# A change to a kernel

A Trainium2 kernel in raw Bass. Each change is traced through the code before it is run; then its result is given, and at the end why.

## The inputs

From the reference program:

~~~python
D_MODEL = 1024
BATCH = 1
SEQ = 256
DEPTH = 2
N_MIXERS = 4
D_FF = 2816
N_MOD = 9
EPS = 1e-6
Q_BLOCK = 128
GRID_W = 64
POOL_WINDOWS = (2, 4, 8, 16)
N_POOL = len(POOL_WINDOWS)
POOL_GROUP = D_MODEL // N_POOL
DIFF_HEADS = 8
DIFF_HEAD_DIM = D_MODEL // DIFF_HEADS // 2
DIFF_V_DIM = 2 * DIFF_HEAD_DIM
ROPE_THETA = 500000.0
ROT_DIM = DIFF_HEAD_DIM // 4
GQA_HEADS = 8
GQA_KV_HEADS = 2
GQA_HEAD_DIM = D_MODEL // GQA_HEADS
GQA_GROUP = GQA_HEADS // GQA_KV_HEADS
GQA_Q_DIM = GQA_HEADS * GQA_HEAD_DIM
GQA_KV_DIM = GQA_KV_HEADS * GQA_HEAD_DIM
AXIAL_THETA = 10000.0
AXIAL_DIM = GQA_HEAD_DIM // 2
CONV_WIDTH = 3
DEPTH_2 = 1
A_HEADS = 8
A_HEAD_DIM = 64
A_WIDTH = A_HEADS * A_HEAD_DIM
MOBA_BLOCK = 256
MOBA_TOPK = 3
MOBA_QCHUNK = 32
ROPE_THETA_2 = 10000.0
B_HEADS = 4
B_HEAD_DIM = 128
B_WIDTH = B_HEADS * B_HEAD_DIM
MLSTM_CHUNK = 64
CONV_WIDTH_2 = 4
D_FF_2 = ((8 * D_MODEL + 3 * 256 - 1) // (3 * 256)) * 256
NORM_EPS = 1e-6
IN_WIDTH = sum(IN_SIZES)
def setup_inputs(seed=0):
    out = dict(first_inputs(seed))
    for name, value in second_inputs(seed + 1).items():
        if name != "x":
            out[name + "_2"] = value
    return out
def setup_inputs(seed=0):
    import zlib
    import numpy as np
    out = dict(_drawn_inputs(seed))
    spreads = {}
    factors = {'norm_mix_g_2': 5.071,
     'b_igate_2': 200.0,
     'mlstm_norm_g_2': 23.625,
     'norm_ffn_g_2': 11.063,
     'norm_final_g_2': 21.585}
    for name, (base, spread) in spreads.items():
        noise = np.random.default_rng([zlib.crc32(name.encode()), seed]).standard_normal(out[name].shape)
        drawn = base * np.exp(spread * noise) if base else spread * noise
        out[name] = __import__('jax').numpy.asarray(drawn.astype(out[name].dtype))
    for name, factor in factors.items():
        out[name] = (out[name] * factor).astype(out[name].dtype)
    return out
~~~

## The kernel

This version passes the check below. Parts that the changes do not touch are left out, as marked.

~~~python
import math
from collections import namedtuple
from contextlib import ExitStack
import numpy as np
import concourse.bass as bass
from concourse import mybir
F32 = mybir.dt.float32
F32R = mybir.dt.float32r
ALU = mybir.AluOpType
ACT = mybir.ActivationFunctionType
AX = mybir.AxisListType
P = 128
D = 1024
S = 256
TB = S // P
KT = D // P
# ... lines 17 to 26 left out
A, B, T, M = 4, 5, 6, 7
# ... lines 28 to 37 left out
    def __init__(self, first, i=None, per=0):
        self.first, self.i, self.per = first, i, per
        self.at = first if i is None else i * per + first
# ... lines 41 to 48 left out
    def next(self, name):
        n = self.n.get(name, 0)
        self.n[name] = n + 1
        if self.i is None:
            return Nth(n)
        return Nth(n, self.i, self.per[name])
    def seen(self, name):
        n = self.n.get(name, 0)
        return n if self.i is None else self.i * self.per[name] + n
# ... lines 58 to 99 left out
def build(nc, d, out):
    ctx = ExitStack()
    def sb(name, cols, dt=F32, parts=P):
        return ctx.enter_context(nc.sbuf_tensor(name, [parts, cols], dt))
    def sem(name):
        return ctx.enter_context(nc.semaphore(name))
    with ctx:
        ps = ctx.enter_context(nc.psum_tensor("ps", [P, 8, BLK], F32))
        raw = sb("raw", RAW * PIECE)
        whi = sb("whi", RING * PIECE, F32R)
        wlo = sb("wlo", RING * PIECE, F32R)
        xres = sb("xres", TB * D)
        nthi = sb("nthi", KT * S, F32R)
        ntlo = sb("ntlo", KT * S, F32R)
        xn = sb("xn", TB * D)
        gate = sb("gate", D)
        hthi = sb("hthi", 2 * 2 * S, F32R)
        htlo = sb("htlo", 2 * 2 * S, F32R)
        arena = sb("arena", 9984)
        ident = sb("ident", P)
        ones = sb("ones", P)
        cols = sb("cols", 120)
        modb = sb("modb", 2 * NMOD * KT)
        modc = sb("modc", 2 * NMOD * KT)
        scol = sb("scol", KT)
        warm = sb("warm", 2)
        cact = sb("cact", KT)
        ss = sb("ss", 2)
        ssg = sb("ssg", 2)
        rstd = sb("rstd", 2)
        rboth = sb("rboth", 2)
# ... lines 131 to 136 stand in the diff
        ntl = ntlo[:, :].rearrange("p (k s) -> p k s", k=KT)
        hth = hthi[:, :].rearrange("p (b k s) -> p b k s", b=2, k=2)
        htl = htlo[:, :].rearrange("p (b k s) -> p b k s", b=2, k=2)
        C_NORM, C_C, C_MIX, C_FFN, C_CONV, C_POOL, C_FINAL = 0, 48, 56, 64, 72, 104, 112
# ... lines 141 to 157 left out
        def halves(buf, at):
            return [buf[:, at + 4 * MCH * i:at + 4 * MCH * (i + 1)].rearrange("p (k n) -> p k n", k=4) for i in range(2)]
        mbuf = [mraw, halves(arena, 5120)]
        mfirst = [mraw, mraw, halves(arena, 5504), halves(arena, 5504)]
# ... lines 162 to 164 left out
        row = arena[:, 9984 - D:9984]
        ar = Arena()
        ar.at = 4 * MCH * 2 + MCH + TB * FFW
# ... lines 168 to 171 left out
        qkv = ar.take(TB * 3 * D).rearrange("p (t n) -> p t n", t=TB)
# ... lines 173 to 205 left out
        ar.at = rest
# ... lines 207 to 210 left out
        hb = xn[:, 0:D].rearrange("p (h t n) -> p h t n", h=HB, t=TB)
# ... lines 212 to 222 left out
        filled = {b: sem(f"filled{b}") for b in (A, B, T, M)}
        xt_done, xn_dve, xn_act = sem("xt_done"), sem("xn_dve"), sem("xn_act")
        drained = {b: sem(f"drained{b}") for b in (A, B, T, M)}
# ... lines 226 to 235 left out
        gate_used, csum_done = sem("gate_used"), sem("csum_done")
# ... lines 237 to 241 left out
        cols_copied = sem("cols_copied")
        row_landed, band_landed, attn_landed, mix_landed, late_landed = (
            sem("row_landed"), sem("band_landed"), sem("attn_landed"), sem("mix_landed"), sem("late_landed"))
# ... lines 245 to 250 stand in the diff
            sem("pcols_ready"), sem("pcol_ready"), sem("shift_landed"), sem("shift_ready"))
        band_v, band_s = sem("band_v"), sem("band_s")
        lam_prod, lam_exp = sem("lam_prod"), sem("lam_exp")
# ... lines 254 to 259 left out
        gated, gab_ready, pick_landed = sem("gated"), sem("gab_ready"), sem("pick_landed")
# ... lines 261 to 271 left out
        MOD_HEAD = [(0, 4), (0, 16), (1, 14), None, None]
        MOD_STEP = [((0, 5), (0, 6)), ((0, 17),), ((1, 7),), ((1, 16),), ()]
        MOD_LOOP = [(0, 7), (1, 0), (1, 8), None, None]
        MOD_TURN = [None, None, None, (1, 17), None]
# ... lines 276 to 278 left out
        TURNS = 3
# ... lines 280 to 287 left out
        START = {"ffn0": 0, "pool": 33, "ffn1": 34, "ffn2": 67, "qkv": 100, "wo": 112, "ffn3": 116, "in": 149,
# ... lines 289 to 314 left out
        def broadcast(row, n):
            return row.rearrange("(a n) -> a n", a=1).to_broadcast([P, n])
        @block.sync
        def _(sp):
# ... lines 319 to 380 left out
            sp.dma_start(ident[:, :], d["ident"]).then_inc(ident_landed, 16)
# ... lines 382 to 406 left out
            sp.dma_start(out[0, P:2 * P, BLK:D], xnt[:, 1, BLK:D]).then_inc(out_done, 16)
# ... lines 408 to 411 left out
        def _(pe):
# ... lines 413 to 418 left out
            def bank(b):
                f = n.next(b)
                if f.first:
                    pe.wait_ge(drained[b], f.at)
                return ps[:, b, :]
# ... lines 424 to 427 left out
            def turned(t, h, first):
# ... lines 429 to 458 left out
            def down_block(w, par, t, start, stop, halves=(0, 1)):
                wh, wl = w
                for h in halves:
                    for k in range(2):
                        mm = three(ps[:, 2 * t + h, :], hth[:, par, k, t * P:(t + 1) * P],
                                   htl[:, par, k, t * P:(t + 1) * P], wh[:, k, h, :], wl[:, k, h, :],
                                   start and k == 0, stop and k == 1)
                return mm
# ... lines 467 to 485 left out
            def turn_inner():
# ... lines 487 to 489 left out
                for k in range(2):
                    for t in range(TB):
                        mm = pe.transpose(o[:, (2 * k + t) * P:(2 * k + t + 1) * P],
                                          sil[:, t, k * P:(k + 1) * P], ident[:, :])
                mm.then_inc(filled[T], 1)
            def turn_one(j, b, into=T):
                pe.wait_ge(drained[b], n.seen(b))
                o = bank(into)
                for k in range(2):
                    mm = pe.transpose(o[:, k * P:(k + 1) * P], sil[:, j, k * P:(k + 1) * P], ident[:, :])
# ... lines 500 to 507 left out
            def turn_chunk():
# ... lines 509 to 511 left out
                for q in range(MCH // P):
                    mm = pe.transpose(o[:, q * P:(q + 1) * P], acc[:, q * P:(q + 1) * P], ident[:, :])
# ... lines 514 to 523 left out
                mm.then_inc(filled[M], 1)
            def turn_row(kept):
                o = bank(M)
# ... lines 527 to 535 stand in the diff
                    mm = pe.transpose(o[:, q * P:(q + 1) * P], cols_[:, 4 * h + q:4 * h + q + 1].to_broadcast([P, P]), ident[:, :])
                mm.then_inc(filled[b], 1)
            def turn_join(blocks=(0, 1)):
                for t in blocks:
                    j = n.next("join").at
                    if j < TB:
                        pe.wait_ge(rdiag_ready, j + 1)
                    for h in range(2):
                        if j >= TB:
                            pe.wait_ge(xs_ready, 2 * (j - TB) + h + 1)
                        for q in range(4):
                            o, c = ps[:, 2 * t + h, q * P:(q + 1) * P], slice((4 * h + q) * P, (4 * h + q + 1) * P)
                            if j >= TB:
                                mm = pe.transpose(o, xnt[:, t, c], ident[:, :])
# ... lines 550 to 552 left out
            def keep_awake(b, count):
                pe.wait_ge(drained[b], n.seen(b))
                for _ in range(count):
                    pe.transpose(ps[:, b, 0:P], ident[:, :], ident[:, :])
            def turn_half(src, t, h):
                b = TURNED[t][h]
                o = bank(b)
                for q in range(4):
                    mm = pe.transpose(o[:, q * P:(q + 1) * P], src[:, t, (4 * h + q) * P:(4 * h + q + 1) * P], ident[:, :])
                mm.then_inc(filled[b], 1)
            def ffn_head(f):
                first, s = n.next("turned").at, n.next("sums").at
                w0, w1 = [], []
                o = bank(A)
                for h in range(2):
                    w0.append(views())
                    turned(0, h, first)
# ... lines 570 to 596 left out
                down_block(d0, 0, 1, True, False).then_inc(w_used, 1)
# ... lines 598 to 600 left out
            def first_head():
# ... lines 602 to 640 left out
                down_block(d0, 0, 1, True, False).then_inc(w_used, 1)
            def ffn_steps(f):
                def step(par, between=None, middle=None, behind=None):
# ... lines 644 to 646 left out
                    down_block(w, 1 - par, 0, False, False)
                    if middle:
                        middle()
                    down_block(w, 1 - par, 1, False, False).then_inc(w_used, 1)
# ... lines 651 to 653 left out
                step(0, middle=turn_chunk if len(MOD_STEP[f]) == 2 else None,
                     behind=turn_chunk if MOD_STEP[f] and not MOD_LOOP[f] else None)
                c = 2 if MOD_LOOP[f] else 0
                turns = TURNS - bool(MOD_TURN[f])
                with pe.Fori(0, turns) as i:
                    n.enter(i, {"piece": 6, A: 2, B: 2, T: 2, **({M: c, "chunk": c} if c else {})})
                    for e in range(2):
                        step(1 - e, turn_chunk if MOD_LOOP[f] else None)
                    n.leave(turns)
                if MOD_TURN[f]:
                    step(1, behind=turn_chunk)
                    step(0)
            def ffn(f, gated):
# ... lines 667 to 671 left out
                ffn_steps(f)
                columns(turn_chunk if MOD_LOOP[f] else None)
                d8 = down_piece()
# ... lines 675 to 680 stand in the diff
                    w.append(views())
                    mm = block_half(o, 0, h, w[h])
# ... lines 683 to 701 stand in the diff
                o = bank(B)
                for h in range(2):
                    block_half(o, 1, h, w[h]).then_inc(w_used, 1)
                if f in (1, 2, 3):
                    turn_join((0,))
                down_block(d9, 1, 1, False, False, halves=(0,))
                turn_one(1, B)
                down_block(d9, 1, 1, False, False, halves=(1,)).then_inc(w_used, 1)
                pe.wait_ge(drained[T], n.seen(T))
                if f == 4:
                    down_block(d10, 0, 1, False, True, halves=(0,)).then_inc(last_half, 1)
                    down_block(d10, 0, 1, False, True, halves=(1,)).then_inc(w_used, 1)
                else:
                    down_block(d10, 0, 1, False, True).then_inc(w_used, 1)
            def pool():
                o = [bank(A), bank(B), bank(T), ps[:, 1, :]]
                for t in range(TB):
# ... lines 719 to 725 left out
                    if t == 0:
                        sum_chunk()
                        pe.wait_ge(pcol_ready, 1)
                        gate_row(pcol, 0, M)
                gate_row(pcol, 1, M)
# ... lines 731 to 879 left out
            def second_mix():
# ... lines 881 to 908 left out
                def turn_gates():
                    pe.wait_ge(gated, 1)
# ... lines 911 to 1080 left out
            pe.transpose(o[:, 256:328], brow[1][:, :], ident[0:72, 0:72]).then_inc(filled[A], 1)
# ... lines 1082 to 1099 left out
        def _(act):
            n = Tally()
            own = Chain(act, act_chain)
            def make_hi():
# ... lines 1104 to 1108 left out
                nc.scalar.activation(whi[:, s * PIECE:(s + 1) * PIECE], raw[:, r * PIECE:(r + 1) * PIECE],
                                     ACT.Copy).then_inc(w_hi, 1)
# ... lines 1111 to 1113 left out
            def pass_by(*banks):
                for b in banks:
                    n.next(b)
                    if b in (A, B):
                        n.next(f"filled {b}")
            def full(b):
                pass_by(b)
                act.wait_ge(filled[b], n.seen(f"filled {b}" if b in (A, B) else b))
                return ps[:, b, :]
# ... lines 1123 to 1135 left out
            def inner_hi(par):
                o = full(T)
                nc.scalar.activation(hthi[:, par * BLK:(par + 1) * BLK], o, ACT.Copy).then_inc(ht_hi, 1)
# ... lines 1139 to 1146 left out
            def gate_row(h, b, scale):
                o = full(b)
                nc.scalar.activation(gate[:, h * BLK:(h + 1) * BLK], o, ACT.Copy, scale=scale).then_inc(drained[b], 1)
# ... lines 1150 to 1164 left out
            def x_hi(t, j):
                for h in range(2):
                    act.wait_ge((xn_dve, xn_act)[h], 2 * j + t + 1)
                    nc.scalar.activation(nth[:, 4 * h:4 * h + 4, t * P:(t + 1) * P],
                                         xnt[:, t, h * BLK:(h + 1) * BLK].rearrange("p (k s) -> p k s", k=4),
                                         ACT.Copy).then_inc(nt_hi, 1)
            def gained_squares(t):
# ... lines 1172 to 1174 left out
                nc.scalar.activation(junk, xnt[:, t, :], ACT.Square, scale=D ** -0.5, accum_out=ssg[:, t:t + 1]).then_inc(zq_done, 1)
            def scaled_rows(t, two_norms=False):
# ... lines 1177 to 1182 left out
                for h in range(2):
                    c = slice(h * BLK, (h + 1) * BLK)
                    nc.scalar.activation(xnt[:, t, c], x[:, t, c], ACT.Copy, scale=r[:, t:t + 1]).then_inc(xs_ready, 1)
            def join(g_cols, shift, splits, tail=None, silu_at=None, gated=False):
                j = n.next("join").at
                squares(0)
                ahead = min(splits[0], 1)
                split(ahead)
                scaled_rows(0)
                split(splits[0] - ahead)
                if tail is not None:
                    gated_half(1, full_at(B, tail + 1))
                    second_half(0, j, g_cols, shift)
                    one_hi(0, 1)
                    x_hi(0, j)
                    split(splits[1])
                else:
                    split(splits[1])
                    second_half(0, j, g_cols, shift)
                    x_hi(0, j)
                split(splits[2])
                if silu_at is not None:
                    nc.scalar.activation(warm[:, silu_at:silu_at + 1], ident[:, 0:1], ACT.Silu)
                squares(1)
                split(splits[3])
                if gated:
                    gated_half(0, full(A))
                scaled_rows(1)
                return j
# ... lines 1212 to 1247 left out
            def scaled_tiles(k0, j):
                act.wait_ge(g_ready, j)
                g_cols, shift = scol, mod_cols(0, 0)
# ... lines 1251 to 1254 left out
            def half_hi(t, h):
                act.wait_ge((xn_dve, xn_act)[t], h + 1)
                nc.scalar.activation(nth[:, 4 * h:4 * h + 4, t * P:(t + 1) * P],
                                     xnt[:, t, h * BLK:(h + 1) * BLK].rearrange("p (k s) -> p k s", k=4), ACT.Copy).then_inc(nt_hi, 1)
# ... lines 1259 to 1298 left out
            def turned_half_hi(t, h, b):
                o = full(b)
                nc.scalar.activation(nth[:, 4 * h:4 * h + 4, t * P:(t + 1) * P],
                                     o.rearrange("p (k s) -> p k s", k=4), ACT.Copy).then_inc(nt_hi, 1)
# ... lines 1303 to 1308 left out
            def keep_row(dst):
                o = full(M)
                nc.scalar.activation(dst, o[0:1, :], ACT.Copy).then_inc(drained[M], 1)
                n.next(M)
            def ffn_steps(f):
                step(0, 0)
                skip_chunk(MOD_HEAD[f])
                for c in MOD_STEP[f]:
                    skip_chunk(c)
                c = 2 if MOD_LOOP[f] else 0
                turns = TURNS - bool(MOD_TURN[f])
                with act.Fori(0, turns) as i:
                    n.enter(i, {"piece": 6, A: 2, B: 2, T: 2, f"filled {A}": 2, **({M: c} if c else {})})
                    for e in range(2):
                        step(1 - e)
                        skip_chunk(MOD_LOOP[f])
                    n.leave(turns)
                if MOD_TURN[f]:
                    step(1)
                    skip_chunk(MOD_TURN[f])
                    step(0)
            def ffn(f, j, cols_, gated):
                if f == 0:
                    first_head()
                else:
                    ffn_head(f, j, *cols_)
                ffn_steps(f)
                split(3)
# ... lines 1337 to 1356 stand in the diff
                    act.wait_ge(pcols_ready, 1)
                    for k in range(KT):
                        nc.scalar.activation(mixed[:, k, :], mixed[:, k, :], ACT.Copy, scale=mod_cols(0, 3)[:, k:k + 1])\
                          .then_inc(shift_ready, 1)
                return START[f"ffn{f}"] + 29
            def scaled_band(t):
                act.wait_ge(rstd_done, TB + t + 1)
                nc.scalar.activation(band[:, 2:4, t, :], band[:, 2:4, t, :], ACT.Copy, scale=rstd[:, t:t + 1]).then_inc(band_s, 1)
            def pool():
                squares(0)
                split(2)
                gated_half(1, full_at(B, START["ffn0"] + 30))
# ... lines 1369 to 1374 left out
                pass_by(A, B, T)
                row = n.next("gate")
                act.wait_ge(gate_used, 2 * row.at)
                for g in range(4):
                    if g % 2 == 0:
                        gate_row(g // 2, M, 1.0)
                    act.wait_ge(pool_mixed, 2 * g + 2)
                    nc.scalar.activation(nth[:, 2 * g:2 * g + 2, :], mixed[:, 2 * g:2 * g + 2, :], ACT.Copy)\
                      .then_inc(pool_hi, 1)
                split(1)
            def diff_attention(j, g_cols, shift):
                def keep(b, t, o):
                    nc.scalar.activation(pair_of(t, 0), o.rearrange("p (g n) -> p g n", g=2), ACT.Copy).then_inc(drained[A], 1)
                def block(b):
                    act.wait_ge(qkv_full, b + 1)
                    o = ps[:, (b + 1) % 2, :]
                    if b < 3:
                        e = nc.scalar.activation(pair_of(0, b + 1), o.rearrange("p (g n) -> p g n", g=2), ACT.Copy)
# ... lines 1393 to 1395 left out
                def turned_qk(h):
                    o = full(T)
                    nc.scalar.activation(qkT[:, h % 2, 0:S], o[:, 0:S], ACT.Copy, scale=HD1 ** -0.5)
                    nc.scalar.activation(qkT[:, h % 2, S:2 * S], o[:, S:2 * S], ACT.Copy).then_inc(drained[T], 1)
# ... lines 1400 to 1411 left out
                def weights(h):
                    o = full(T)
                    if h == 4:
                        act.wait_ge(gate_used, 2 * n.seen("gate"))
                    nc.scalar.activation(avT_of[h].rearrange("p t k q -> p (t k q)"), o, ACT.Copy).then_inc(drained[T], 1)
# ... lines 1417 to 1429 left out
                for h in range(7):
# ... lines 1431 to 1438 left out
                    if h == 6:
                        for t in range(TB):
                            act.wait_ge(early_turned, t + 1)
                            nc.scalar.activation(nth[:, 0:4, t * P:(t + 1) * P],
                                                 ps[:, 2 * t + 1, :].rearrange("p (k s) -> p k s", k=4),
                                                 ACT.Copy).then_inc(nt_hi, 1)
# ... lines 1445 to 1456 left out
                act.wait_ge(gate_used, 2 * row.at)
# ... lines 1458 to 1460 left out
            def second_mix(j, g_cols):
                def keep(b, t, o):
                    nc.scalar.activation(convin[:, b, t, :], o, ACT.Copy).then_inc(drained[A], 1)
# ... lines 1464 to 1477 left out
                def others(b, dst, func=ACT.Copy):
                    act.wait_ge(w_used, START["in"] + 2 * b + 7)
# ... lines 1480 to 1504 left out
                nc.scalar.activation(r1, r1, ACT.Exp, scale=-1.0).then_inc(rows_done, 1)
# ... lines 1506 to 1508 left out
                def decays(h):
                    pass_by(T, A)
                    act.wait_ge(decay_in, h + 1)
                    nc.scalar.activation(decay, decay, ACT.Exp, scale=-1.0).then_inc(decay_out, 1)
# ... lines 1513 to 1524 left out
                def turned_pair():
                    o = full(T)
                    nc.scalar.activation(qTa, o[:, 0:S], ACT.Copy, scale=HDA ** -0.5)
                    nc.scalar.activation(kTa, o[:, S:2 * S], ACT.Copy).then_inc(drained[T], 1)
# ... lines 1529 to 1543 left out
                for h in range(HA + 1):
# ... lines 1545 to 1549 left out
                    if h:
# ... lines 1551 to 1565 left out
                        nc.scalar.activation(paT, o[:, 0:3 * P], ACT.Copy).then_inc(drained[M], 1)
# ... lines 1567 to 1591 left out
            norm = scol, mod_cols(0, 0)
# ... lines 1593 to 1599 left out
            norm = scol, mod_cols(0, 6)
            j = join(*norm, (0, 0, 0, 1))
            at = ffn(1, j, norm, True)
            norm = scol, mod_cols(1, 0)
            j = join(*norm, (2, 1, 1, 0), tail=at)
            at = ffn(2, j, norm, True)
            norm = scol, mod_cols(1, 3)
            j = join(*norm, (2, 1, 1, 0), tail=at)
            diff_attention(j, *norm)
            norm = scol, mod_cols(1, 6)
            j = join(*norm, (0, 0, 1, 1), silu_at=0, gated=True)
            at = ffn(3, j, norm, True)
            norm = scol, None
            j = final_join(norm[0], at)
            second_mix(j, norm[0])
            norm = cols[:, C_FFN:C_FFN + KT], None
# ... lines 1616 to 1627 left out
            nc.scalar.activation(xnt[:, 1, 0:BLK], xnt[:, 1, 0:BLK], ACT.Copy, scale=rstd[:, 1:2]).then_inc(y_ready, 1)
        @block.vector
        def _(dve):
# ... lines 1631 to 1643 left out
            def pass_by(*banks):
                for b in banks:
                    n.next(b)
                    if b in (A, B):
                        n.next(f"filled {b}")
            def full(b):
                pass_by(b)
                dve.wait_ge(filled[b], n.seen(f"filled {b}" if b in (A, B) else b))
                return ps[:, b, :]
# ... lines 1653 to 1790 left out
            def ffn_steps(f):
# ... lines 1792 to 1812 left out
                else:
# ... lines 1814 to 1817 left out
                    if MOD_STEP[f]:
                        keep_turned(chunk_at(*MOD_STEP[f][0]))
                c = 2 if MOD_LOOP[f] else 0
                turns = TURNS - bool(MOD_TURN[f])
                with dve.Fori(0, turns) as i:
                    n.enter(i, {"piece": 6, A: 2, f"filled {A}": 2, B: 2, T: 2, "silu": 4, "inner": 2,
                                **({M: c, "chunk": c, "sum": c} if c else {})})
                    for e in range(2):
                        if c:
                            step(1 - e, i * 8 + (chunk_at(*MOD_LOOP[f]) + 4 * (e - 1)))
# ... lines 1828 to 1832 left out
                if MOD_TURN[f]:
# ... lines 1834 to 1837 left out
                    keep_turned(chunk_at(*MOD_TURN[f]))
# ... lines 1839 to 1841 left out
            def ffn(f, j, cols_, gated):
                if f == 0:
                    first_head()
                else:
                    ffn_head(f, j, *cols_)
                ffn_steps(f)
                if f == 0:
                    norm_cols(norm_col(0, 1), mod_cols(0, 4))
                    v.engine_nop().then_inc(pcols_ready, 1)
# ... lines 1851 to 1856 stand in the diff
                split(1)
                inner_lo(1)
                if c:
                    add_chunk(halves=(1,), of=c)
                if f == 3:
                    split(1)
                pass_by(A)
                product(0, A)
                one_lo(0, 0)
                if c:
# ... lines 1867 to 1883 stand in the diff
                    dve.wait_ge(sums_read[t], s.at + 1)
                    v.engine_nop().then_inc(gate_used, 1)
                    v.tensor_tensor(x[:, t, :], x[:, t, :], xnt[:, t, :], ALU.add).then_inc(x_ready, 1)
                else:
                    v.tensor_tensor(x[:, t, :], x[:, t, :], o, ALU.add).then_inc(sums_read[t], 1)
                    dve.wait_ge(sums_read[t], s.at + 1)
                    v.engine_nop().then_inc(x_ready, 1)
                n.next("x")
# ... lines 1892 to 1898 left out
            def norm_cols(g_cols, scale):
                dve.wait_ge(drained[M], n.seen(M))
                own.link(v.scalar_tensor_tensor(scol[:, :], scale, 1.0, g_cols, ALU.add, ALU.mult))
                own.wait()
            def first_half(t, j, g_cols, shift):
                dve.wait_ge(xt_done, 4 * j + 2 * t + 1)
                for k in range(4):
                    e = v.tensor_scalar(xnt[:, t, k * P:(k + 1) * P], ps[:, 2 * t, k * P:(k + 1) * P],
                                        g_cols[:, k:k + 1], None if shift is None else shift[:, k:k + 1],
                                        ALU.mult, *(() if shift is None else (ALU.add,)))
                e.then_inc(xn_dve, 1)
            def x_lo(t, halves=(0, 1)):
                for h in halves:
                    dve.wait_ge(nt_hi, n.next("turned half").at + 1)
# ... lines 1913 to 1916 left out
            def pool_join(g_cols, shift, scale, last):
                j = n.next("join").at
                norm_cols(g_cols, scale)
                v.engine_nop().then_inc(g_ready, 1)
                joined(0, last, (M, M))
                joined(1, last, (M, M))
                dve.wait_ge(rstd_done, n.next("rstd").at + 1)
                n.next("rstd")
                split(1)
                first_half(0, j, scol[:, :], shift)
# ... lines 1927 to 1933 stand in the diff
                    g_cols = scol[:, :]
                v.engine_nop().then_inc(g_ready, 1)
                joined(0, last, gated)
                split(splits[0])
                n.next("rstd")
                if tail:
                    n.next(B)
                    product(1, B)
                first_half(0, j, g_cols, shift)
                if tail:
                    one_lo(0, 1)
                x_lo(0)
                split(splits[1])
                joined(1, last, gated)
                r = n.next("rstd").at
                if hold:
                    dve.wait_ge(rstd_done, r + 1)
                split(splits[2])
                return j, (g_cols, shift)
            def final_join(g_cols, last):
                j = n.next("join").at
# ... lines 1955 to 1961 stand in the diff
                n.next("rstd")
                n.next(B)
                product(1, B)
# ... lines 1965 to 1971 stand in the diff
                n.next("rstd")
                return j, (scol[:, :], None)
            def blocks_head(j, cols_, p, keep, ahead=None):
                pass_by(A)
                first_half(1, j, *cols_)
                split(1)
                x_lo(1)
                keep(1, 0, full(B))
                if ahead is not None:
# ... lines 1981 to 1985 left out
            def turned_half_lo(t, h, b):
                pass_by(b)
                dve.wait_ge(nt_hi, n.next("turned half").at + 1)
# ... lines 1989 to 1999 left out
            def mix(g):
                o = full((A, B, T)[g]) if g < 3 else ps[:, 1, :]
# ... lines 2002 to 2009 left out
            def mixed_lo(g):
                dve.wait_ge(pool_hi, g + 1)
# ... lines 2012 to 2018 stand in the diff
                n.next(B)
                product(1, B)
                one_lo(0, 1)
# ... lines 2022 to 2028 stand in the diff
                mix(0)
                mix(1)
# ... lines 2031 to 2036 left out
                pass_by(M, M)
            def diff_attention(j, cols_):
                def keep(b, t, o):
                    v.tensor_copy(qkv[:, t, 2 * D:2 * D + BLK], o).then_inc(drained[B], 1)
                def others(b):
                    dve.wait_ge(w_used, START["qkv"] + 2 * b + 7)
# ... lines 2043 to 2045 left out
                    else:
                        e = v.tensor_copy(qkv[:, 1, 2 * D + BLK:3 * D], o)
# ... lines 2048 to 2057 left out
                blocks_head(j, cols_, START["qkv"], keep, lam_sums)
# ... lines 2059 to 2093 left out
                for h in range(8):
# ... lines 2095 to 2101 left out
                    if h == 6:
                        for t in range(TB):
                            dve.wait_ge(nt_hi, n.next("turned half").at + 1)
# ... lines 2105 to 2115 left out
            def second_mix(j, cols_):
                def keep(b, t, o):
                    v.tensor_copy(convin[:, b, t, :], o).then_inc(drained[B], 1)
                def others(b, dst):
                    dve.wait_ge(w_used, START["in"] + 2 * b + 7)
# ... lines 2121 to 2134 left out
                v.tensor_tensor(gz, o[:, 0:16].rearrange("p (t g) -> p t g", t=TB),
                                gbias.unsqueeze(1).to_broadcast([P, TB, 8]), ALU.add).then_inc(gated, 1)
# ... lines 2137 to 2306 left out
                def gated_branch(t):
# ... lines 2308 to 2310 left out
                    else:
                        dve.wait_ge(w_used, START["in"] + 25)
# ... lines 2313 to 2349 left out
            o = full(A)
# ... lines 2351 to 2359 left out
            def normed(layer, j):
                return {"g_cols": norm_col(layer, j), "shift": mod_cols(layer, 3 * j), "scale": mod_cols(layer, 3 * j + 1)}
            j, norm = n.next("join").at, (scol[:, :], mod_cols(0, 0))
            ffn(0, j, norm, True)
# ... lines 2364 to 2372 stand in the diff
            j, norm = final_join(cols[:, C_MIX:C_MIX + KT], START["in"] - 1)
            second_mix(j, norm)
            j, norm = join(cols[:, C_FFN:C_FFN + KT], None, splits=(1, 1, 0), last=START["ffn4"] - 1, gated=None)
            ffn(4, j, norm, False)
            joined(0, START["end"] - 1, None)
# ... lines 2378 to 2385 left out
            for h in range(2):
                if h == 0:
                    dve.wait_ge(last_half, 1)
                else:
                    dve.wait_ge(w_used, START["end"] + 1)
# ... lines 2391 to 2398 left out
            v.tensor_scalar(xnt[:, 1, BLK:D], xnt[:, 1, BLK:D], rstd[:, 1:2], None, ALU.mult).then_inc(y_half, 1)
        @block.gpsimd
        def _(pool):
# ... lines 2402 to 2411 left out
            def load_own_chunk(layer, chunk, i, behind=(), halves=(0, 1)):
                src = d["mod_w"][layer].rearrange("(k p) n -> p k n", p=P)
                for h in halves:
# ... lines 2415 to 2418 left out
            def load_loop(f):
                layer, first = MOD_LOOP[f]
                with pool.Fori(0, TURNS) as i:
                    n.enter(i, {"chunk": 2})
# ... lines 2423 to 2428 stand in the diff
                if MOD_TURN[f]:
                    pool.wait_ge(w_used, START[f"ffn{f}"] + 8)
# ... lines 2431 to 2440 stand in the diff
                g.tensor_scalar(ss[:, t:t + 1], ss[:, t:t + 1], 1.0 / D, EPS, ALU.mult, ALU.add)\
                 .then_inc(rstd_v, 1)
                pool.wait_ge(rstd_v, r + 1)
# ... lines 2444 to 2452 left out
                if turn:
                    pool.wait_ge(rstd_done, r + 1)
                    g.tensor_scalar(rdiag[:, t * P:(t + 1) * P], ident[:, :], rstd[:, t:t + 1], None, ALU.mult)\
# ... lines 2456 to 2472 left out
                g.tensor_tensor(x1, tmp[0], tmp[1], ALU.subtract)
                own.link(g.tensor_tensor(x2, tmp[2], tmp[3], ALU.add))
            def skip(k=1, **kw):
# ... lines 2476 to 2482 stand in the diff
                rms(turn=False, two_norms=two_norms)
            for h in range(2):
                for j in (2, 0):
                    load_own_chunk(*MOD_FIRST[j], j, halves=(h,))
# ... lines 2487 to 2498 left out
            skip(a=1, m=6)
            pool.wait_ge(raw_landed[1], 64)
            load_chunk(*MOD_HEAD[0])
            pool.wait_ge(w_hi, 7)
            load_chunk(*MOD_STEP[0][0])
            load_chunk(*MOD_STEP[0][1])
            load_loop(0)
            load_chunk(*MOD_NINTH[0])
            pool.wait_ge(acc_step, 11 * KT)
            pool.dma_start(band.rearrange("p g t s -> p (g t s)"), d["band"]).then_inc(band_landed, 16)
            pool.dma_start(mixed.rearrange("p k s -> p (k s)"), broadcast(d["bsum"], KT * S)).then_inc(shift_landed, 16)
            load_chunk(*MOD_LAST[0], behind=1)
            pool.wait_ge(drained[M], n.seen(M) + 4)
            g.tensor_tensor(pcol, mod_cols(0, 5), cols[:, C_POOL:C_POOL + KT], ALU.mult).then_inc(pcol_ready, 1)
            banks_of(0)
            load_chunk(*MOD_POOL, behind=1)
            rms(turn=False)
            load_chunk(*MOD_HEAD[1], behind=1)
            skip(a=1, b=1, t=1, m=3)
            join()
# ... lines 2519 to 2524 left out
            pool.dma_start(subln, broadcast(d["diff_subln_g"], P)).then_inc(attn_landed, 16)
            pool.dma_start(rope1.rearrange("p c t j -> p (c t j)"), d["rope1"]).then_inc(attn_landed, 16)
            pool.dma_start(lamrow, broadcast(d["diff_lambda"].rearrange("a j -> (a j)"), 256)).then_inc(attn_landed, 16)
            load_chunk(*MOD_HEAD[2])
            join()
            load_chunks(2)
            banks_of(2)
            join()
            pool.wait_ge(attn_landed, 48)
            half = ROT // 2
            def rope_heads(t, f):
                heads = qkv[:, t, 0:2 * D].rearrange("p (i f h j) -> p i f h j", i=2, f=4, j=HD1)[:, :, f]
# ... lines 2537 to 2545 left out
            for t in range(TB):
                skip(a=1, b=1)
# ... lines 2548 to 2574 left out
            pool.dma_start(row, broadcast(d["final_g"], D)).then_inc(row_landed, 16)
# ... lines 2576 to 2579 left out
            pool.dma_start(gbias[:, 0:4], broadcast(d["b_igate_2"][0], 4)).then_inc(mix_landed, 16)
            pool.dma_start(gbias[:, 4:8], broadcast(d["b_fgate_2"][0], 4)).then_inc(mix_landed, 16)
# ... lines 2582 to 2597 left out
            pool.dma_start(norm_b, broadcast(d["mlstm_norm_g_2"][0], 512)).then_inc(late_landed, 16)
# ... lines 2599 to 2602 left out
            pool.dma_start(row, broadcast(d["norm_final_g_2"], D)).then_inc(row_landed, 16)
# ... lines 2604 to 2606 left out
            g.tensor_scalar(ss[:, 1:2], ss[:, 1:2], 1.0 / D, EPS, ALU.mult, ALU.add).then_inc(rstd_v, 1)
            pool.wait_ge(rstd_v, r + 1)
            pool.wait_ge(sq_done, r + 2)
            g.tensor_scalar(ss[:, 1:2], ssg[:, 1:2], 1.0 / D, ss[:, 1:2], ALU.mult, ALU.add).then_inc(rstd_v, 1)
# ... lines 2611 to 2625 left out
~~~

## The check

Each version is built for the chip and then run in the instruction-level simulator with its race detector on. The run must end, and the outputs must be finite and agree with the reference within bounds. A version can fail by a data race, a semaphore race, a deadlock, NaN or inf, wrong values, a read of memory that it has not written, or a refusal by the build. The simulator fills memory that was never written with NaN and refuses most reads of bytes that still belong to an earlier tile.

## Change 1, to the kernel above

~~~diff
--- before.py
+++ after.py
@@ -131,6 +131,7 @@
         rdiag = sb("rdiag", TB * P)
         power = sb("power", 2)
         small = sb("small", 96)
+        grow = sb("grow", P)[0:KT, :]
         x = xres[:, :].rearrange("p (t n) -> p t n", t=TB)
         xnt = xn[:, :].rearrange("p (t n) -> p t n", t=TB)
         nth = nthi[:, :].rearrange("p (k s) -> p k s", k=KT)
@@ -245,6 +246,9 @@
         consts_set, cact_ready = sem("consts_set"), sem("cact_ready")
         out_done, y_ready, y_half = sem("out_done"), sem("y_ready"), sem("y_half")
         last_half, z_row = sem("last_half"), sem("z_row")
+        gate_sent, gate_landed = sem("gate_sent"), sem("gate_landed")
+        gate_rows = nc.dram_tensor("gate_rows", (4, D), F32, kind="Internal").ap()
+        GATE_JOIN = (0, 2, 3, 5)
         dve_chain, pool_chain, act_chain = sem("dve_chain"), sem("pool_chain"), sem("act_chain")
         pool_diff, pool_mixed, pool_hi, pool_lo = sem("pool_diff"), sem("pool_mixed"), sem("pool_hi"), sem("pool_lo")
         pcols_ready, pcol_ready, shift_landed, shift_ready = (
@@ -527,9 +531,9 @@
                 for q in range(MCH // P):
                     mm = pe.matmul(o[:, q:q + 1], kept[:, q * P:(q + 1) * P], ones[0:1, 0:1], start=True, stop=True)
                 mm.then_inc(filled[M], 1)
-            def gate_rows(cols_, banks=(M, T)):
-                for h, b in enumerate(banks):
-                    gate_row(cols_, h, b)
+            def turn_gate(cols_):
+                o = bank(M)
+                pe.transpose(o[0:KT, 0:P], cols_, ident[:, :]).then_inc(filled[M], 1)
             def gate_row(cols_, h, b):
                 o = bank(b)
                 for q in range(4):
@@ -675,6 +679,8 @@
                 pe.wait_ge(drained[T], n.seen(T))
                 down_block(d8, 0, 0, False, False)
                 turn_inner()
+                if gated is not None:
+                    turn_gate(gated)
                 w = []
                 o = bank(A)
                 for h in range(2):
@@ -683,19 +689,14 @@
                 mm.then_inc(filled[A], 1)
                 d9 = down_piece()
                 pe.wait_ge(drained[T], n.seen(T))
-                down_block(d9, 1, 0, False, False, halves=(0, 1) if gated is not None else (0,))
+                down_block(d9, 1, 0, False, False, halves=(0,))
                 if MOD_NINTH[f]:
                     turn_chunk()
                 turn_one(0, A)
-                if gated is not None:
-                    gate_row(gated, 0, B)
-                else:
-                    down_block(d9, 1, 0, False, False, halves=(1,))
+                down_block(d9, 1, 0, False, False, halves=(1,))
                 d10 = down_piece()
                 pe.wait_ge(drained[T], n.seen(T))
                 down_block(d10, 0, 0, False, True).then_inc(sums_done, 1)
-                if gated is not None:
-                    gate_row(gated, 1, M)
                 down_block(d8, 0, 1, False, False).then_inc(w_used, 1)
                 if MOD_LAST[f]:
                     sum_chunk()
@@ -1337,20 +1338,17 @@
                 inner()
                 split(1)
                 inner_hi(1)
+                if gated:
+                    n.next("gate")
+                    o = full(M)
+                    nc.scalar.activation(grow, o[0:KT, 0:P], ACT.Copy, scale=0.5).then_inc(drained[M], 1)
                 skip_chunk(MOD_NINTH[f])
                 if f == 3:
                     split(1)
                 gated_half(0, full(A))
                 one_hi(0, 0)
-                if gated:
-                    g = n.next("gate")
-                    if g.first:
-                        act.wait_ge(gate_used, 2 * g.at)
-                    gate_row(0, B, 0.5)
                 if f < 3:
                     split(1)
-                if gated:
-                    gate_row(1, M, 0.5)
                 skip_chunk(MOD_LAST[f])
                 if f == 0:
                     act.wait_ge(shift_landed, 16)
@@ -1851,6 +1849,8 @@
                 split(2)
                 if MOD_LOOP[f]:
                     keep_turned(chunk_at(*MOD_LOOP[f]) + 4 * (2 * TURNS - 1))
+                if gated:
+                    pass_by(M)
                 split(1)
                 c = MOD_NINTH[f] and add_chunk(halves=(0,))
                 inner()
@@ -1867,17 +1867,17 @@
                     keep_turned(chunk_at(*MOD_NINTH[f]))
                 if MOD_LAST[f]:
                     add_chunk()
-                if gated:
-                    pass_by(M, B)
-            def joined(t, last, gated=(M, B)):
+            def joined(t, last, gated=None):
                 s = n.next(f"sums {t}")
                 if t == 0:
                     dve.wait_ge(sums_done, s.at + 1)
                 else:
                     dve.wait_ge(w_used, last + 2)
                 o = ps[:, 2 * t:2 * t + 2, :].rearrange("p b n -> p (b n)")
-                if gated:
-                    if t == 0:
+                if gated is not None:
+                    if t == 0 and gated in range(4):
+                        dve.wait_ge(gate_landed, 16 * (gated + 1))
+                    elif t == 0:
                         for b in gated:
                             dve.wait_ge(drained[b], n.seen(b))
                     v.tensor_tensor(xnt[:, t, :], o, gate[:, :], ALU.mult).then_inc(sums_read[t], 1)
@@ -1927,7 +1927,7 @@
                 x_lo(0)
                 split(3)
                 return j, (scol[:, :], shift)
-            def join(g_cols, shift, splits, last, gated=(M, B), scale=None, tail=False, hold=False):
+            def join(g_cols, shift, splits, last, gated=None, scale=None, tail=False, hold=False):
                 j = n.next("join").at
                 if scale is not None:
                     norm_cols(g_cols, scale)
@@ -1955,7 +1955,7 @@
                 own.link(v.tensor_tensor(scol[:, :], g_cols, cols[:, C_FINAL:C_FINAL + KT], ALU.mult))
                 own.wait()
                 v.engine_nop().then_inc(g_ready, 1)
-                joined(0, last)
+                joined(0, last, 3)
                 gained(0)
                 dve.wait_ge(rboth_done, 1)
                 split(1)
@@ -1965,7 +1965,7 @@
                 first_half(0, j, scol[:, :], None)
                 one_lo(0, 1)
                 x_lo(0)
-                joined(1, last)
+                joined(1, last, 3)
                 gained(1)
                 dve.wait_ge(rboth_done, 2)
                 split(1)
@@ -2012,7 +2012,7 @@
                 v.tensor_tensor(ntl[:, 2 * g:2 * g + 2, :], mixed[:, 2 * g:2 * g + 2, :],
                                 nth[:, 2 * g:2 * g + 2, :].bitcast(F32), ALU.subtract).then_inc(pool_lo, 1)
             def pool():
-                joined(0, START["pool"] - 1)
+                joined(0, START["pool"] - 1, 0)
                 split(1)
                 keep_chunk(chunk_at(*MOD_LAST[0]))
                 c = add_chunk(halves=(0,))
@@ -2022,7 +2022,7 @@
                 dve.wait_ge(band_landed, 16)
                 scaled_band(0)
                 add_chunk(halves=(1,), of=c)
-                joined(1, START["pool"] - 1)
+                joined(1, START["pool"] - 1, 0)
                 keep_chunk(chunk_at(*MOD_POOL))
                 scaled_band(1)
                 dve.wait_ge(shift_ready, KT)
@@ -2364,9 +2364,9 @@
             pool()
             j, norm = pool_join(**normed(0, 2), last=START["ffn1"] - 1)
             ffn(1, j, norm, True)
-            j, norm = join(**normed(1, 0), splits=(2, 1, 1), last=START["ffn2"] - 1, tail=True)
+            j, norm = join(**normed(1, 0), splits=(2, 1, 1), last=START["ffn2"] - 1, gated=1, tail=True)
             ffn(2, j, norm, True)
-            j, norm = join(**normed(1, 1), splits=(2, 1, 1), last=START["qkv"] - 1, tail=True, hold=True)
+            j, norm = join(**normed(1, 1), splits=(2, 1, 1), last=START["qkv"] - 1, gated=2, tail=True, hold=True)
             diff_attention(j, norm)
             j, norm = join(**normed(1, 2), splits=(0, 0, 1), last=START["ffn3"] - 1, gated=(M, T), hold=True)
             ffn(3, j, norm, True)
@@ -2423,6 +2423,14 @@
                     for e in range(2):
                         load_chunk(layer, i * 2 + (first + e))
                     n.leave(TURNS)
+            def pass_gate(f):
+                turned = len(MOD_STEP[f]) + bool(MOD_HEAD[f]) + bool(MOD_TURN[f]) + (2 * TURNS if MOD_LOOP[f] else 0)
+                pool.wait_ge(drained[M], n.seen(M) + 2 * (f == 0) + turned + 1)
+                pool.dma_start(gate_rows[f].rearrange("(j p) -> j p", p=P), grow).then_inc(gate_sent, 16)
+                pool.wait_ge(gate_sent, 16 * (f + 1))
+                if f:
+                    pool.wait_ge(gate_used, 2 * GATE_JOIN[f])
+                pool.dma_start(gate[:, :], broadcast(gate_rows[f], D)).then_inc(gate_landed, 16)
             def load_chunks(f):
                 for c in MOD_STEP[f]:
                     load_chunk(*c)
@@ -2431,10 +2439,14 @@
                     load_chunk(*MOD_TURN[f])
                 if MOD_LOOP[f]:
                     load_loop(f)
+                if f == 0:
+                    pass_gate(f)
                 if MOD_NINTH[f]:
                     load_chunk(*MOD_NINTH[f])
                 if MOD_LAST[f]:
                     load_chunk(*MOD_LAST[f])
+                if 0 < f < 4:
+                    pass_gate(f)
             def rms_of(t, turn=True, two_norms=False):
                 r = n.next("rstd").at
                 pool.wait_ge(sq_done, r + 1)
@@ -2476,7 +2488,7 @@
                 for name, b in (("a", A), ("b", B), ("t", T), ("m", M)):
                     n.n[b] = n.n.get(b, 0) + kw.get(name, 0) * k
             def banks_of(f, gated=True):
-                skip(a=11, b=11 + gated - (f == 0), t=14 - (f == 0),
+                skip(a=11, b=11 - (f == 0), t=14 - (f == 0),
                      m=2 * (f == 0) + len(MOD_STEP[f]) + sum(bool(m[f]) for m in (MOD_HEAD, MOD_TURN, MOD_NINTH, MOD_LAST)) + (2 * TURNS if MOD_LOOP[f] else 0)
                      + gated)
             def join(two_norms=False):
~~~

### Trace

1. The hunks, in order.
 - SBUF: new `grow`, 128 fp32 columns, viewed as `[0:KT, :]` = [8, 128].
 - New semaphores `gate_sent`, `gate_landed`; DRAM scratch `gate_rows` (4, 1024); list `GATE_JOIN`.
 - PE: `gate_rows(...)` helper is replaced by `turn_gate`, one transpose into bank M (7).
 - PE ffn tail: `turn_gate(gated)` after `turn_inner()`; the two `gate_row` calls into B and M go; the d9 halves keep their split around `turn_one(0, A)`.
 - ACT ffn: copies M into `grow` at scale 0.5; both `gate_row` drains go, with the `gate_used` wait.
 - DVE ffn: `pass_by(M)` moves earlier, `pass_by(M, B)` goes. `joined` takes an index 0..3 and waits `gate_landed`; its callers pass 3, 0, 1, 2.
 - Pool: new `pass_gate(f)`, called from `load_chunks(f)`; `banks_of` loses one B.

2. Is the transpose legal? `cols_` is [128, 8], so the output `o[0:KT, 0:P]` is [8, 128] fp32: 512 B inside bank 7. ACT reads the same [8, 128] and writes SBUF `grow`. The shapes and engine access agree. `grow` costs 512 B per partition; the total cannot be formed because RAW, RING and others are left out.

3. Are the gate columns written when the transpose reads them? `turn_gate` runs `o = bank(M)`, and `bank` waits `drained[M]` for every earlier use of M. For f=0 the columns are chunks (0, 4) and (0, 5), turned from MOD_HEAD and MOD_STEP; for f=3 they are (1, 16) and (1, 17), the latter from MOD_TURN. All are turned into M before the tail. The body of `keep_turned` is left out; on the printed lines the wait covers the drain of each of them.

4. Do the M counts agree over engines? For f=0 PE turns head 1, step 2 and loop 6 = 9 chunks, the loop's last one coming out in `columns(turn_chunk)`. Then comes `turn_gate`, then MOD_NINTH and MOD_LAST. ACT skips the same 9, takes `full(M)`, then skips the ninth. DVE does `keep_turned` for the loop's last chunk and then `pass_by(M)`. Each puts the gate in the slot before the ninth. Formerly the tail used one B and one M for the gate; now one M only. `banks_of` keeps `+ gated` for m and drops it for b, which matches.

5. The removed ACT wait was `act.wait_ge(gate_used, 2 * g.at)`, guarding overwrites of `gate`. Its stand-in on Pool is `pool.wait_ge(gate_used, 2 * GATE_JOIN[f])`. Gate users in order are ffn0, pool, ffn1, ffn2, diff attention, ffn3, indices 0 to 5, so (0, 2, 3, 5) is right: for f=1 it waits for 4, two joins of two blocks each. This closes the overwrite for f = 1, 2, 3; f=0 has no previous join that reads `gate`.

6. Is the DRAM round trip ordered? The Trainium skill's DMA page says that two DMAs through one queue are not ordered and that only the full completion count is. `pool.wait_ge(gate_sent, 16 * (f + 1))` stands between the write to `gate_rows[f]` and the broadcast read. The count presumes that every earlier f has also sent: f=1 needs 32, f=2 needs 48, f=3 needs 64. That presumption calls for a look at who calls `pass_gate`.

7. Who calls `pass_gate(0)`? Its only printed call is `if f == 0: pass_gate(f)` inside `load_chunks`. So `load_chunks(0)` must be called. The Pool body for the first ffn is printed without a gap from `skip(a=1, m=6)` through `join()`. It has `load_chunk(*MOD_HEAD[0])`, `load_chunk(*MOD_STEP[0][0])`, `load_chunk(*MOD_STEP[0][1])`, `load_loop(0)`, `load_chunk(*MOD_NINTH[0])`, the band and `mixed` DMAs, `load_chunk(*MOD_LAST[0], behind=1)`, the `pcol` multiply, `banks_of(0)`, `load_chunk(*MOD_POOL, behind=1)`, `rms(turn=False)`. It loads the chunks of f=0 by hand and never calls `load_chunks(0)`; no hunk adds `pass_gate(0)` there.

8. Could an omitted line call it? The omitted lines just before `skip(a=1, m=6)` and after the `join()` are untouched by the diff. A `load_chunks(0)` there would load `MOD_STEP[0]`, the loop, ninth and last chunks a second time, which the passing code, whose chunk uses are counted, has no place for. The printed `load_chunks(2)` shows the helper's use for later ffns. So the f == 0 branch is never entered.

9. What waits on it? DVE, after `ffn(0, ...)`, runs `pool()`, whose first line is `joined(0, START["pool"] - 1, 0)`. There `t == 0 and gated in range(4)` holds, so DVE does `dve.wait_ge(gate_landed, 16)`. The only increment of `gate_landed` is the broadcast in `pass_gate`. With f=0 absent the value is 0 and the earliest possible raise is `pass_gate(1)`.

10. Can `pass_gate(1)` come first and release DVE? Pool meets `rms(turn=False)` before the second ffn's work; `rms_of` waits `sq_done`, which ACT's `squares(0)` gives after the residual of the first join. That residual is `v.tensor_tensor(x..., xnt..., ALU.add).then_inc(x_ready, 1)` on DVE, behind the stuck wait. `squares` is left out, but even if Pool passed, `pass_gate(1)` waits for a `drained[M]` count reached only in ffn1's tail, which needs DVE. Were it somehow reached, `gate_sent` would stand at 16 against a wait of 32. No increment frees the cycle.

11. Does anything fail earlier? Up to this wait, ffn0 runs with the checked M and B counts; ACT writes `grow`, drains M, and nothing reads `grow`. DVE's `gate` read lies behind the wait, so unwritten `gate` bytes are not read. The remaining callers with index 1, 2, 3 come after. The later `gated=(M, T)` of diff attention takes the tuple branch, since a tuple is not in `range(4)`.

12. Weighing: the stall at `gate_landed >= 16` in the first join is certain on every schedule and comes before any use of the new gate path. The handshake, bank counts and overwrite waits close elsewhere. The forecast is a deadlock: DVE would wait for a row that Pool never sends, with Pool, ACT and PE stopping behind it.

Verdict before the run: it deadlocks (chance of passing: 4 in 100).

### Result

The version deadlocked.

~~~text
DeadlockException: Deadlock detected!
simulate(): machine quiescent with 22 timeline(s) still parked — deadlock:
  core 0 I-10476: parked on SemWait { wait: SyncWait { sync_type: semaphore, id: 147, ant_name: Some("sq_done"), wait_mode: sem_ge_imm, wait_value: Some(3), wait_reg: None }, receive_overhead_ns: 35 }
  core 0 I-10933: parked on SemWait { wait: SyncWait { sync_type: semaphore, id: 104, ant_name: Some("w_lo"), wait_mode: sem_ge_reg, wait_value: None, wait_reg: Some("SP_tmp_216") }, receive_overhead_ns: 0 }
  core 0 I-1621: parked on SemWait { wait: SyncWait { sync_type: semaphore, id: 114, ant_name: Some("drained5"), wait_mode: sem_ge_imm, wait_value: Some(10), wait_reg: None }, receive_overhead_ns: 12 }
  core 0 I-6698: parked on SemWait { wait: SyncWait { sync_type: semaphore, id: 145, ant_name: Some("x_ready"), wait_mode: sem_ge_imm, wait_value: Some(3), wait_reg: None }, receive_overhead_ns: 8 }
  core 0 I-8505: parked on SemWait { wait: SyncWait { sync_type: semaphore, id: 176, ant_name: Some("gate_landed"), wait_mode: sem_ge_imm, wait_value: Some(16), wait_reg: None }, receive_overhead_ns: 7 }
[cut]
~~~

## Trying a fix

Steps 7 to 9 found it: `I-8505` waits for `gate_landed` 16, and the hand-written Pool sequence never calls `pass_gate(0)`. The call belongs before `banks_of(0)`, and after the ninth chunk's load, because DVE adds that chunk before `inner()`, which likely feeds the gate's turn.

~~~diff
--- before.py
+++ after.py
@@ -2523,4 +2523,5 @@
             pool.wait_ge(drained[M], n.seen(M) + 4)
             g.tensor_tensor(pcol, mod_cols(0, 5), cols[:, C_POOL:C_POOL + KT], ALU.mult).then_inc(pcol_ready, 1)
+            pass_gate(0)
             banks_of(0)
             load_chunk(*MOD_POOL, behind=1)
~~~

The call raises `gate_sent` and `gate_landed` to 16 each, so later sends also find their totals. Its M count is 2 + 9 + 1 = 12 above the base; the ninth and last chunks are 13 and 14. All chunk loads for this ffn precede it, so DVE and ACT can reach the drain. The risks are left-out uses of `gate`, the space for `grow` and unseen calls of `load_chunks` for ffn1 and ffn3; none has visible evidence against it. Chance of passing: 86 in 100.

The patched version passed the check.

The passing run confirms the cure: row 0 is now sent, and the later totals of `gate_sent` are reached. It was not run on a chip. The place after the ninth chunk rested partly on a guess at left-out lines. The patch gives up sending row 0 before the last chunk's load is issued. The dead `if f == 0:` branch in `load_chunks`, ahead of the ninth load, remains to be removed.

## Why change 1 failed

The deciding rule comes from the code: a wait needs an increment that some engine issues, and a helper's branch issues nothing for an index with which the helper is never called.

Before the change the DVE waited in `joined` for `drained[M]` and `drained[B]`, which ACT's `gate_row` calls raised inside the same ffn. No Pool transfer stood between the gate row and its reader.

A chip would hang too, because every DMA that raises the semaphore (`pass_gate` for a later f) stands behind this wait (not run).

The trace in hindsight. The forecast was right. Steps 7, 9 and 10 decided it.

Step 1 is false in "the d9 halves keep their split around `turn_one(0, A)`": for a gated ffn the old line was `halves=(0, 1)` before `turn_one(0, A)`, and the split is new there. Step 12's "before any use of the new gate path" holds only for the reads of `gate`: as step 11 says, the copy into `grow` in the tail of the first ffn runs before the stall.

Recounted and holding: 1 + 2 + 6 = 9 chunks in step 4, waits of 32, 48 and 64 in step 6, joins 0, 2, 3, 5 in step 5.

Step 8 rested on left-out Pool lines and step 10 partly on the left-out `squares`; the failing run bears both out. Step 2 left the space total open and step 3 leaned on the left-out `keep_turned`; the patched version built and gave right values, which bears out the space for `grow` and the gate columns.

To carry over. When a change adds a hand-over inside a helper that branches on an index, list the calls of that helper for every index a consumer waits on; an index whose work is written out by hand elsewhere never reaches the branch, and its wait has no increment.
